# A change to a kernel

A Trainium2 kernel in raw Bass. Each change is traced through the code before it is run; then its result is given, and at the end why.

## The inputs

From the reference program:

~~~python
D_MODEL = 1024
BATCH = 1
SEQ = 512
DEPTH = 1
N_MIXERS = 4
QBLOCK = 128
NORM_EPS = 1e-6
NEG_BIG = -1e30
F32 = jnp.float32
DA_HEADS = 8
DA_HEAD_DIM = 64
DA_IN_WIDTH = 3 * DA_HEADS * 2 * DA_HEAD_DIM
NSA_HEADS = 16
NSA_KV_GROUPS = 2
NSA_HEAD_DIM = 64
NSA_QBLOCK = 64
CMP_BLOCK = 32
CMP_STRIDE = 16
CMP_HIDDEN = 256
SEL_BLOCK = 64
N_SELECT = 8
WINDOW = 512
NSA_IN_WIDTH = NSA_HEADS * NSA_HEAD_DIM + 6 * NSA_KV_GROUPS * NSA_HEAD_DIM + 3 * NSA_HEADS
GDN_HEADS = 8
GDN_HEAD_DIM = 128
GDN_CHUNK = 64
GDN_IN_WIDTH = 4 * GDN_HEADS * GDN_HEAD_DIM + 2 * GDN_HEADS
CONV_WIDTH = 4
LRU_WIDTH = D_MODEL
LRU_BLOCKS = 4
LRU_C = 8.0
N_GROUPS = 4
EXPERTS_PER_GROUP = 4
N_EXPERTS = N_GROUPS * EXPERTS_PER_GROUP
TOP_K_IN_GROUP = 2
D_EXPERT = 512
DEPTH_2 = 2
CHUNK = 64
HEAD_DIM = 64
ROPE_THETA = 10000.0
EPS = 1e-6
NEG = -1e30
A_HEADS = 8
IDX_HEADS = 4
IDX_DIM = 64
IDX_TOPK_MAX = 256
B_HEADS = 8
B_PAST_CHUNKS = 8
B_REL_CLIP = 256
C_HEADS = 8
D_HEADS = 8
D_KV_HEADS = 2
def setup_inputs(seed=0):
    out = dict(first_inputs(seed))
    for name, value in second_inputs(seed + 1).items():
        if name != "x":
            out[name + "_2"] = value
    return out
def setup_inputs(seed=0):
    import zlib
    import numpy as np
    out = dict(_drawn_inputs(seed))
    spreads = {}
    factors = {'da_q_norm': 3.175,
     'da_k_norm': 2.86,
     'da_lambda_k2': 5.115,
     'moe_b_group': 3.511,
     'moe_b_router': 16.874,
     'idx_k_ln_b_2': 45.192,
     'sinks_2': 37.552,
     'ffn_conv_b_2': 8.668,
     'norm_ffn': 3.338,
     'norm_mix_g_2': 3.858,
     'idx_k_ln_g_2': 8.0,
     'rel_bias_2': 4.61}
    for name, (base, spread) in spreads.items():
        noise = np.random.default_rng([zlib.crc32(name.encode()), seed]).standard_normal(out[name].shape)
        drawn = base * np.exp(spread * noise) if base else spread * noise
        out[name] = jnp.asarray(drawn.astype(out[name].dtype))
    for name, factor in factors.items():
        out[name] = (out[name] * factor).astype(out[name].dtype)
    return out
~~~

## The kernel

This version passes the check below. Parts that the changes do not touch are left out, as marked.

~~~python
from contextlib import ExitStack
import numpy as np
import concourse.bass as bass
from concourse import mybir
F32 = mybir.dt.float32
F32R = mybir.dt.float32r
I32 = mybir.dt.int32
U32 = mybir.dt.uint32
ALU = mybir.AluOpType
ACT = mybir.ActivationFunctionType
AX_X = mybir.AxisListType.X
P = 128
T = 512
D = 1024
DC = D // P
TT = T // P
# ... lines 17 to 97 left out
def emit_wait(eng, sem, value):
    if isinstance(value, int) and value <= 0:
        return
    eng.wait_ge(sem, value)
# ... lines 102 to 109 left out
class Stage(ExitStack):
# ... lines 111 to 113 left out
    def sem(self, name):
        s = self.nc.alloc_semaphore(f"{self.name}_{name}")
        self.sems.append(s)
        return s
    def dma_sem(self, name):
        return self.nc.alloc_semaphore(f"{self.name}_{name}")
    def __exit__(self, *exc):
        if exc[0] is None:
            nums = sorted(s.num for s in self.sems)
            first = 0
            for n in range(1, len(nums) + 1):
                if n == len(nums) or nums[n] != nums[n - 1] + 1:
                    self.nc.gpsimd.sem_clear(range(nums[first], nums[n - 1] + 1))
                    first = n
# ... lines 128 to 130 left out
class Chip:
    def __init__(self, nc, ctx, a):
        self.nc, self.ctx, self.a = nc, ctx, a
        def sb(name, shape, dt=F32):
# ... lines 135 to 144 left out
    def product(self, out, w, x, start, stop):
        (wh, wl), (xh, xl) = w, x
        mm = self.nc.tensor.matmul
        mm(out, wh, xh, start=start, stop=False)
        mm(out, wh, xl, start=False, stop=False)
        return mm(out, wl, xh, start=False, stop=stop)
# ... lines 151 to 153 left out
    def p(self, name, i=0, n=None):
        x, y = PARAMS[name]
        return self.param[:, x + i:(y if n is None else x + i + n)]
    def bank(self, i):
        return self.ps[:, i, :]
class Place:
    def __init__(self, nc, at, prefix=""):
        self.nc, self.at, self.prefix = nc, (at + 31) // 32 * 32, prefix
    def __call__(self, name, shape, dt=F32):
        n = 4
        for x in shape[1:]:
            n *= x
        t = self.nc.alloc_sbuf_tensor_at(self.prefix + name, shape, dt, offset=self.at)
        self.at += (n + 31) // 32 * 32
        return t
class Ring:
# ... lines 170 to 172 left out
        self.high = [place(f"{name}_wh{s}", [P, DC, P], F32R) for s in range(3)]
        self.low = [place(f"{name}_wl{s}", [P, DC, P], F32R) for s in range(3)]
        self.landed, self.rounded, self.split, self.used = (
            [st.sem(f"{n}{s}") for s in range(3)] for n in ("landed", "rounded", "split", "used"))
    def load(self, sp, i):
        s, n = i % 3, i // 3
        src = self.jobs[i]
        emit_wait(sp, self.split[s], n)
        sp.dma_start(self.slab[s][:, 0:src.shape[1], :], src).then_inc(self.landed[s], 16)
    def round(self, act, i):
        if i >= len(self.jobs):
            return
        s, n = i % 3, i // 3
        k = self.jobs[i].shape[1]
        act.wait_ge(self.landed[s], 16 * n + 16)
        emit_wait(act, self.used[s], n)
        self.c.nc.scalar.copy(self.high[s][:, 0:k, :], self.slab[s][:, 0:k, :]).then_inc(self.rounded[s], 1)
    def rest(self, pool, i):
        if i >= len(self.jobs):
            return
        s, n = i % 3, i // 3
        k = self.jobs[i].shape[1]
        pool.wait_ge(self.rounded[s], n + 1)
        self.c.nc.gpsimd.tensor_tensor(self.low[s][:, 0:k, :], self.slab[s][:, 0:k, :],
                                       self.high[s][:, 0:k, :].bitcast(F32), ALU.subtract).then_inc(self.split[s], 1)
# ... lines 198 to 206 left out
    def parts(self, pe, i):
        s = i % 3
        pe.wait_ge(self.split[s], i // 3 + 1)
        return self.high[s], self.low[s]
    def done(self, mm, i):
        mm.then_inc(self.used[i % 3], 1)
    def wait_used(self, eng, i):
        eng.wait_ge(self.used[i % 3], i // 3 + 1)
class Norms:
    def __init__(self, c, st, place):
        self.c = c
        self.rs, self.ssum, self.col = place("rs", [P, T]), place("ssum", [P, T]), place("rscol", [P, TT])
# ... lines 219 to 225 left out
    def low(self, dve, k, m, gain):
# ... lines 227 to 238 left out
    def high(self, act, k, m, gain):
# ... lines 240 to 242 left out
    def square(self, act, k, m, sqt):
        self.have(act, k, m)
        if m:
            emit_wait(act, self.summed, 7 * k + max(m - 2, 0))
        else:
            emit_wait(act, self.inverted, k)
# ... lines 249 to 260 left out
    def columns(self, pe, k):
        pe.wait_ge(self.inverted, k + 1)
        for tt in range(TT):
            mm = self.c.nc.tensor.matmul(self.c.ps[:, 7, 8 * tt:8 * tt + 1], self.rs[0:1, P * tt:P * tt + P],
                                         self.c.k("ones")[0:1, 0:1], start=True, stop=True)
        mm.then_inc(self.spread, 1)
    def keep_columns(self, dve, nth):
        dve.wait_ge(self.spread, nth + 1)
        self.c.nc.vector.tensor_copy(self.col[:, :], self.c.ps[:, 7, 0:8 * TT:8]).then_inc(self.col_ok, 1)
# ... lines 270 to 273 left out
ROPE, DIRECT = ("dsa", "sink"), ("rel", "forget")
FIRST = {"rel": 4, "dsa": 0, "forget": 0, "sink": 4}
class Pairs:
    def __init__(self, c, st, name, kinds, ring, j0, o0, norms, k, buf, biases, nth, select=None):
        self.c, self.kinds, self.ring, self.j0, self.o0, self.norms, self.k = c, kinds, ring, j0, o0, norms, k
# ... lines 279 to 299 stand in the diff
    def keys(kind, qt):
        return (128 * max(qt - 1, 0) if kind == "sink" else 0), 128 * (qt + 1)
# ... lines 302 to 323 left out
    def load_bias(self, sp, r):
# ... lines 325 to 327 left out
        emit_wait(sp, self.shifted, 8 * r)
# ... lines 329 to 336 left out
    def swap(self, sp, job):
        for r in range(4, 8):
            for i in self.parts(r)[:2]:
                if self.job(r, i) + 6 != job:
                    continue
                raw, swapped = self.buf["raw"], self.buf["swapped"]
                have, swap = ((self.q_raw, self.q_swap), (self.k_raw, self.k_swap))[i]
                sp.wait_ge(have, r - 3)
                emit_wait(sp, self.q_half2, r - 3 if i else r - 4)
                emit_wait(sp, self.k_half2, self.kv(r) - 4)
                for at in range(0, P, 32):
# ... lines 348 to 357 stand in the diff
    def gpsimd(self, pool):
        c, nc, ring, buf = self.c, self.c.nc, self.ring, self.buf
        def mask(r):
            kind, btile = self.kind(r), buf["btile"]
            if kind == "rel":
                pool.wait_ge(self.b_in, 16 * r + 16)
                for s in range(2):
                    d = btile[:, s, T - P:T]
                    nc.gpsimd.tensor_tensor(d, d, c.k("cmask"), ALU.add).then_inc(self.b_ok, 1)
            elif kind == "forget":
                pool.wait_ge(self.b_in, 64 * r + 64)
                for s in range(2):
                    for qt in range(TT):
                        d = btile[:, s, OFF[qt] + P * qt:OFF[qt] + P * qt + P]
                        nc.gpsimd.tensor_tensor(d, d, c.k("cband")[:, T - P:T], ALU.add).then_inc(self.b_ok, 1)
        def turn(r, i):
            swap, half2, ready = ((self.q_swap, self.q_half2, self.q_ok), (self.k_swap, self.k_half2, self.k_ok))[i]
            pool.wait_ge(swap, 64 * (r - 3))
            pool.wait_ge(ready, self.kv(r) if i else r)
# ... lines 377 to 390 stand in the diff
        o = (buf["o_high"], buf["o_low"])
        last = self.chunk(7)
        early = [i for i in range(DC) if i != last]
# ... lines 394 to 401 left out
        def turn(r, kind, g):
            for j in range(TT):
                if g:
                    pe.wait_ge(self.copied, 8 * (r - 1) + j + 1)
                for qt in range(j, min(TT, j + 2) if kind == "sink" else TT):
                    k0, _ = self.keys(kind, qt)
                    at = OFF[qt] + P * j - k0
# ... lines 409 to 415 stand in the diff
                    for g in range(2):
                        rows = slice(HD * g, HD * g + HD)
                        mm = nc.tensor.matmul(c.ps[rows, 7, P * j:T], v[:, j, rows], probT[:, g, j, P * j:T],
# ... lines 419 to 424 stand in the diff
                            rows = slice(HD * g, HD * g + HD)
                            mm = nc.tensor.matmul(c.ps[rows, 7, P * qt:P * qt + P], v[:, j, rows],
                                                  probT[:, g, j, P * qt:P * qt + P], start=(j == max(qt - 1, 0)),
                                                  stop=(j == qt))
            mm.then_inc(self.pv_done, 1)
# ... lines 430 to 439 stand in the diff
        for r in range(9):
# ... lines 441 to 449 stand in the diff
                if r == 1 and before_scores:
                    before_scores(pe)
                pe.wait_ge(self.q_ok, r)
                pe.wait_ge(self.k_ok, self.kv(r))
                scores(ka, ORDER if ka == "sink" else ORDER[:4])
            if go and r > 1:
                project(r, 0)
            if not go:
                pe.wait_ge(self.o_ok, 7)
# ... lines 459 to 464 left out
            if kv:
                project(r, 1)
            if not go:
                fill(1, early, True)
            if r == 0 and after_k:
                after_k(pe)
# ... lines 471 to 489 stand in the diff
        def finish(m, rest):
            pe.wait_ge(self.o_ok, 8)
            mm = ring.multiply(pe, self.o0 + m, c.bank(4 + m), o, [(j, j) for j in rest], False, True)
            ring.done(mm, self.o0 + m)
# ... lines 494 to 499 stand in the diff
        c, nc, ring, buf = self.c, self.c.nc, self.ring, self.buf
# ... lines 501 to 510 left out
        def copy_turned(r, kind, g):
            for j in range(TT):
                hi = min(T, P * (j + 2)) if kind == "sink" else T
                act.wait_ge(self.turned, 8 * (r - 1) + 4 * g + j + 1)
                nc.scalar.copy(probT[:, g, j, P * j:hi], c.ps[:, j, P * j:hi]).then_inc(self.copied, 1)
        def raw_out(r, i):
            ring.wait_used(act, self.job(r, i))
# ... lines 518 to 523 stand in the diff
            rope, kv = go and self.kind(r) in ROPE, go and not self.shared(r)
            if attend:
                exps(r, ka, ORDER if ka == "sink" else ORDER[:4])
            if rope:
# ... lines 528 to 533 stand in the diff
                ring.round(act, self.job(r, 0) + 3)
            if rope and kv:
# ... lines 536 to 538 left out
            if kv:
                ring.round(act, self.job(r, 1) + 3)
# ... lines 541 to 552 stand in the diff
    def vector(self, dve, after_q=None, after_k=None, last=None):
        c, nc, ring, buf, rs, col = self.c, self.c.nc, self.ring, self.buf, self.norms.rs, self.norms.col
        nmax, total, inv, esink, sink_u = (buf[n] for n in ("nmax", "total", "inv", "esink", "sink_u"))
        qT, kT, v, tmp, tmp2 = (buf[n] for n in ("qT", "kT", "v", "tmp", "tmp2"))
        def shift(r, kind, tiles, at):
            for t, (qt, s) in enumerate(tiles):
                i = COL[qt, s]
                dve.wait_ge(self.scored, 6 * (r - 1) + (6 if kind == "sink" else SCORED_AT[at + t]))
# ... lines 561 to 576 left out
        def direct(r, i):
            ring.wait_used(dve, self.job(r, i))
            emit_wait(dve, self.scored, 6 * r)
            dst = (qT, kT)[i]
            nc.vector.scalar_tensor_tensor(out=dst[:, :], in0=c.bank(4 + i), scalar=QK_SCALE if i == 0 else 1.0,
                                           in1=rs[:, :], op0=ALU.mult, op1=ALU.mult)\
              .then_inc((self.q_ok, self.k_ok)[i], 1)
        def rotated(r, i):
# ... lines 585 to 588 left out
            dve.wait_ge(self.rope_ok, 2)
            nc.vector.scalar_tensor_tensor(out=tmp[:, i, :], in0=c.bank(4 + i), scalar=QK_SCALE if i == 0 else 1.0,
                                           in1=buf["cosr"][:, :], op0=ALU.mult, op1=ALU.mult).then_inc(half, 1)
            dve.wait_ge(half, r - 3)
# ... lines 593 to 602 stand in the diff
                if ka == "dsa":
                    dve.wait_ge(self.select.marked, 6)
                if ka == "sink":
                    s0 = PARAMS["sinks"][0] + 2 * (r - 5)
                    pair = c.param[:, s0:s0 + 2]
                    nc.vector.tensor_copy(sink_u[:, :, 0], pair).then_inc(self.sink_ok, 1)
                    nc.vector.tensor_scalar(sink_u[:, :, 1], pair, -1.0, None, ALU.mult).then_inc(self.sink_ok, 1)
                    dve.wait_ge(self.sink_ok, 2 * (r - 4))
# ... lines 611 to 616 left out
                if go and not rope:
                    direct(r, 0)
                normalise(r, ka, ORDER[4:], 1)
            elif go and not rope:
                direct(r, 0)
# ... lines 622 to 628 stand in the diff
                self.select.top_keys(dve, r - 1, 0)
            if go and not rope:
# ... lines 631 to 633 left out
            if rope:
                rotated(r, 0)
                if kv:
# ... lines 637 to 647 stand in the diff
            if attend:
                dve.wait_ge(self.o_high, r)
                at = self.chunk(r - 1)
                nc.vector.tensor_tensor(buf["o_low"][:, at, :], c.bank(7), buf["o_high"][:, at, :].bitcast(F32),
                                        ALU.subtract).then_inc(self.o_ok, 1)
# ... lines 653 to 656 left out
class Back:
    def __init__(self, c, ring, j0, pieces, norms, k, gain, sqt, src, banks, done=None, base=0,
                 taps=None):
        self.c, self.ring, self.j0, self.pieces, self.norms, self.k = c, ring, j0, pieces, norms, k
        self.gain, self.sqt, self.src, self.banks, self.done, self.base = gain, sqt, src, banks, done, base
        self.taps = taps
    def job(self, m, a):
        return self.j0 + self.pieces * m + a
    def bank(self, m):
        return self.c.bank(self.banks[m % 3])
# ... lines 667 to 680 left out
    def vector(self, dve):
        for m in range(DC):
            self.ring.wait_used(dve, self.job(m, self.pieces - 1))
# ... lines 684 to 701 left out
class Up:
    def __init__(self, c, ring, layer, j0, norms, k, buf, sems):
        self.c, self.ring, self.layer, self.j0, self.norms, self.k, self.buf = c, ring, layer, j0, norms, k, buf
        self.evac, self.based, self.tap1, self.tap0, self.gated, self.multiplied, self.out_high, self.done = sems
        self.cw, self.cb = PARAMS["convw"][0] + layer * 2 * FC * 3, PARAMS["convb"][0] + layer * 2 * FC
    def weight(self, j, v, tap):
        at = self.cw + (j + v * FC) * 3 + tap
        return self.c.param[:, at:at + 1]
    def nth(self, j, v):
        return 2 * (FC * self.layer + j) + v
    def tensor(self, pe):
        c, ring = self.c, self.ring
# ... lines 714 to 730 left out
    def sum(self, j, v):
        return self.buf["acc"][:, 2 if v else j % 2, :]
    def scalar(self, act):
        c, nc, ring, hid = self.c, self.c.nc, self.ring, self.buf["hid_high"]
# ... lines 735 to 754 left out
    def vector(self, dve):
        c, nc, buf, ring, rs = self.c, self.c.nc, self.buf, self.ring, self.norms.rs
        dve.wait_ge(self.norms.inverted, self.k + 1)
        for j in range(FC):
# ... lines 759 to 775 left out
            dve.wait_ge(self.tap0, self.nth(j, 1) + 1)
            emit_wait(dve, self.done, jj - 1)
# ... lines 778 to 780 left out
            nc.vector.tensor_tensor(buf["hid_low"][:, j, :], c.bank(4 + j % 2), buf["hid_high"][:, j, :].bitcast(F32),
                                    ALU.subtract).then_inc(self.done, 1)
class Select:
    def __init__(self, c, st, ring, j0, norms, buf):
        self.c, self.ring, self.j0, self.norms, self.buf = c, ring, j0, norms, buf
        (self.w_in, self.w_high, self.w_ok, self.weighed) = (
            st.sem(f"sel_{n}") for n in ("w_in", "w_high", "w_ok", "weighed"))
    def begin(self, st, buf):
        self.buf.update(buf)
        (self.evac, self.meaned, self.step, self.sq, self.varred, self.rooted, self.rotated, self.ready, self.scored,
         self.reluded, self.accd, self.kready, self.logged, self.turned, self.taken, self.centred, self.wi_ok,
         self.half, self.scaled, self.marked) = (
             st.sem(f"sel_{n}") for n in (
# ... lines 794 to 798 left out
        c, ring, x, buf = self.c, self.ring, self.norms.x, self.buf
# ... lines 800 to 810 left out
    def tensor_weigh(self, pe):
        c, x, buf = self.c, self.norms.x, self.buf
        pe.wait_ge(self.w_ok, 1)
        for j in range(DC):
            mm = c.product(c.ps[0:4, 3, :], (buf["wwh"][:, j, :], buf["wwl"][:, j, :]),
                           (x[0][:, j, :], x[1][:, j, :]), j == 0, j == DC - 1)
# ... lines 817 to 823 stand in the diff
                                     c.k("ident")[0:4, 0:4])
        mm.then_inc(self.turned, 1)
        for m, i in enumerate((1, 2)):
            nc.tensor.matmul(c.bank(i), c.k("rot"), raw[:, i, :], start=True, stop=True).then_inc(self.rotated, 1)
        pe.wait_ge(self.norms.col_ok, 1)
# ... lines 829 to 839 left out
    def tensor_scores(self, pe):
        c, fin = self.c, self.buf["fin"]
        pe.wait_ge(self.ready, 3)
        pe.wait_ge(self.wi_ok, 1)
        for t, qt in enumerate((1, 2, 3)):
            for h in range(4):
# ... lines 846 to 848 left out
                c.nc.tensor.matmul(c.ps[:, h, 0:P * (qt + 1)], fin[hd, 1 + h // 2, P * qt:P * qt + P],
                                   fin[hd, 0, 0:P * (qt + 1)], start=True, stop=True).then_inc(self.scored, 1)
# ... lines 851 to 853 left out
        buf = self.buf
# ... lines 855 to 857 left out
        buf = self.buf
# ... lines 859 to 862 left out
        buf = self.buf
# ... lines 864 to 866 left out
        c, nc, buf = self.c, self.c.nc, self.buf
# ... lines 868 to 872 left out
        c, nc, buf = self.c, self.c.nc, self.buf
# ... lines 874 to 881 left out
        c, nc, buf, rs, ring = self.c, self.c.nc, self.buf, self.norms.rs, self.ring
# ... lines 883 to 885 left out
            nc.vector.tensor_tensor(buf["sraw"][:, i, :], c.bank(i), rs[:, :], ALU.mult).then_inc(self.evac, 1)
        dve.wait_ge(self.weighed, 1)
        nc.vector.tensor_tensor(buf["wiT"][0:4, :], c.ps[0:4, 3, :], rs[0:4, :], ALU.mult).then_inc(self.evac, 1)
    def vector_after_q(self, dve):
        c, nc, buf = self.c, self.c.nc, self.buf
        raw, tmp, fin, wi = (buf[n] for n in ("sraw", "stmp", "fin", "wi"))
# ... lines 892 to 903 left out
    def vector_after_k(self, dve):
        c, nc, buf = self.c, self.c.nc, self.buf
        raw, tmp, tmp2, fin = (buf[n] for n in ("sraw", "stmp", "stmp2", "fin"))
# ... lines 907 to 918 left out
    def vector_scores(self, dve):
        c, nc, buf = self.c, self.c.nc, self.buf
        wi, rel, selb = buf["wi"], buf["rel"], buf["selb"]
# ... lines 922 to 944 left out
        nc, buf = self.c.nc, self.buf
# ... lines 946 to 954 left out
        for _ in range(share):
# ... lines 956 to 962 left out
class Gate:
    def __init__(self, c, st, norms, buf):
        self.c, self.norms, self.buf = c, norms, buf
# ... lines 966 to 968 left out
    def load(self, sp):
        sp.dma_start(self.buf["wf"][:, :, :], self.c.a["w_forget"]).then_inc(self.w_in, 16)
# ... lines 971 to 975 left out
        buf = self.buf
# ... lines 977 to 979 left out
        buf = self.buf
# ... lines 981 to 984 left out
        c, buf, x = self.c, self.buf, self.norms.x
# ... lines 986 to 991 left out
    def scalar(self, act):
        c, nc, buf = self.c, self.c.nc, self.buf
        ab, e = buf["g_ab"], buf["g_e"]
# ... lines 995 to 1000 left out
    def vector(self, dve, k):
        c, nc, buf = self.c, self.c.nc, self.buf
        x, low, ab, one, cum = (buf[n] for n in ("g_x", "g_low", "g_ab", "g_one", "g_cum"))
# ... lines 1004 to 1021 left out
    def load(self, sp, g):
        sp.dma_start(self.c.h[:, 2 * g:2 * g + 2, :], self.c.a["xT"][:, 2 * g:2 * g + 2, :]).then_inc(self.landed[g], 16)
# ... lines 1024 to 1030 left out
        self.c, self.ring, self.norms, self.buf = c, ring, norms, buf
        self.o0 = 24
# ... lines 1033 to 1042 left out
    def job(self, r, i):
        return 3 * r + i
# ... lines 1045 to 1071 left out
        c, nc, ring, buf, x = self.c, self.c.nc, self.ring, self.buf, self.norms.x
# ... lines 1073 to 1095 left out
        def project(r, i, ready=None):
            mm = ring.multiply(pe, self.job(r, i), c.bank(4 + i), x, [(j, j) for j in range(DC)], True, True, ready)
            ring.done(mm, self.job(r, i))
# ... lines 1099 to 1108 left out
        def turn_v(r):
            pe.wait_ge(self.v_copied, r + 1)
            for j in range(TT):
                mm = nc.tensor.transpose(c.ps[:, 6, P * j:P * j + P], vT[:, P * j:P * j + P], c.k("ident"))
            mm.then_inc(self.v_turned, 1)
# ... lines 1114 to 1173 left out
        c, nc, ring, buf = self.c, self.c.nc, self.ring, self.buf
# ... lines 1175 to 1230 left out
        c, nc, buf = self.c, self.c.nc, self.buf
# ... lines 1232 to 1240 left out
        nc, buf = self.c.nc, self.buf
# ... lines 1242 to 1248 left out
        c, nc, ring, buf, rs, col = self.c, self.c.nc, self.ring, self.buf, self.norms.rs, self.norms.col
# ... lines 1250 to 1338 left out
        self.c, self.ring, self.norms, self.buf, self.experts = c, ring, norms, buf, experts
        self.j0 = 24
# ... lines 1341 to 1344 left out
    def bank(self, m):
        return self.c.bank(4 + m % 3)
    def store(self, sp):
        sp.wait_ge(self.rowed, 8)
        for tt in range(TT):
# ... lines 1350 to 1354 left out
        c, nc, ring, buf = self.c, self.c.nc, self.ring, self.buf
        xw, wr = buf["xw"], buf["wr"]
        def chunk(i, rows=True):
            pe.wait_ge(self.whole_ok, i + 1)
            nc.tensor.matmul(c.ps[0:20, 2, :], wr[:, i, :], xw[:, i, :], start=(i == 0), stop=(i == DC - 1))\
              .then_inc(self.logits, 1)
            if rows:
                turn(i)
# ... lines 1363 to 1378 left out
        chunk(7, rows=False)
        pe.wait_ge(self.norms.summed, 14)
        for tt in range(TT):
# ... lines 1382 to 1385 left out
        for tt in range(TT):
# ... lines 1387 to 1391 left out
        c, nc, ring, buf, norms = self.c, self.c.nc, self.ring, self.buf, self.norms
# ... lines 1393 to 1426 left out
        self.c, self.out, self.buf, self.listed = c, out, buf, listed
# ... lines 1428 to 1431 left out
    def load(self, sp):
        c, a, buf = self.c, self.c.a, self.buf
        sp.dma_start(buf["wr"][:, :, :], a["w_route"]).then_inc(self.out.w_in, 16)
        sp.dma_start(buf["rec"][:, :, :, :], a["rec"]).then_inc(self.rec_in, 16)
        sp.dma_start(c.slots[:, 24, :], a["empty"][0:P, :]).then_inc(self.rec_in, 16)
# ... lines 1437 to 1441 left out
        c, buf = self.c, self.buf
# ... lines 1443 to 1459 left out
        nc, buf = self.c.nc, self.buf
# ... lines 1461 to 1464 left out
        c, nc, buf = self.c, self.c.nc, self.buf
# ... lines 1466 to 1469 left out
        first = c.k("first")
# ... lines 1471 to 1522 left out
        for tt in range(TT):
# ... lines 1524 to 1547 left out
        c, nc, buf = self.c, self.c.nc, self.buf
# ... lines 1549 to 1551 left out
        for tt in range(TT):
            nc.vector.tensor_scalar(C[:, tt, :], c.k("iota"), dst[:, tt:tt + 1], None, ALU.is_equal)\
                .then_inc(self.found2, 1)
        for tt in range(TT):
# ... lines 1556 to 1559 left out
        c, nc, buf = self.c, self.c.nc, self.buf
# ... lines 1561 to 1575 left out
        self.c, self.buf, self.route, self.ring, self.ring_job = c, buf, route, ring, ring_job
# ... lines 1577 to 1591 left out
    def last(self, eng):
        return eng.value_load(self.c.tiles[0:1, 24:25], min_val=PAIRS // P - 1, max_val=MAX_TILES - 1)
    def nth(self, i, k, end=False):
# ... lines 1595 to 1597 left out
    def buffer(self, i, k, end=False):
        return (k if isinstance(i, int) and i == 0 else (k - 8 if end else k) + 2) % RING
    def parted(self, i, k, end=False):
# ... lines 1601 to 1605 left out
    def rest(self, dve, i, k, end=False):
        b = self.buffer(i, k, end)
        dve.wait_ge(self.rounded, self.nth(i, k, end) + 1)
        self.c.nc.vector.tensor_tensor(self.buf["wl"][b][:, :], self.piece(k), self.buf["wh"][b][:, :].bitcast(F32),
                                       ALU.subtract).then_inc(self.split, 1)
    def round(self, act, i, k, end=False):
        if k % 2 == 0:
            act.wait_ge(self.w_in[k // 2], 16 * i + (0 if k >= 8 else 16))
        emit_wait(act, self.used, self.nth(i, k, end) - RING + 1)
        self.c.nc.scalar.copy(self.buf["wh"][self.buffer(i, k, end)][:, :], self.piece(k)).then_inc(self.rounded, 1)
# ... lines 1616 to 1622 left out
    def load(self, sp, i, first, before, expert=None):
        a, slabs = self.c.a, self.slabs
        e = expert
        if e is None:
            e = sp.value_load(self.c.tiles[0:1, bass.ds(i, 1)], min_val=0, max_val=N_EXP - 1)
        x = first // 4
        src = a[("w_gate", "w_up", "w_down")[x]]
        for k in (first, first + 2):
            if before is not None:
                for j in (k, k + 1):
                    wait_apart(sp, *self.parted(before, j), self.passed_sp)
            n = slabs["gud"[x]].shape[1] // 2
            at = slice(n * (k - first) // 2, n * (k - first) // 2 + n)
            rows = src[e:e + 1, :, at] if isinstance(e, int) else src[bass.ds(e, 1), :, at]
            sp.dma_start(slabs["gud"[x]][:, at, :], rows.rearrange("a p k m -> (a p) k m")).then_inc(self.w_in[k // 2], 16)
# ... lines 1638 to 1647 left out
        repeat(sp, self.count(sp), body, peel=2)
# ... lines 1649 to 1654 left out
        for tt in range(TT):
# ... lines 1656 to 1662 left out
        c, nc, buf = self.c, self.c.nc, self.buf
# ... lines 1664 to 1707 left out
        c, nc, buf = self.c, self.c.nc, self.buf
        xT, hT, hh, xg, high, low = (buf[n] for n in ("xT", "hT", "hh", "xg", "wh", "wl"))
# ... lines 1710 to 1731 left out
        def down(i, at, end=False):
# ... lines 1733 to 1769 left out
        down(n, n, end=True)
        pe.wait_ge(self.hot, 2 * TT)
        for some in (range(5), range(5, DC)):
# ... lines 1773 to 1785 left out
                    mm = nc.tensor.matmul(c.ps[:, DEALT[m], P * tt:P * tt + P], buf["sum"][0][:, tt, P * m:P * m + P],
                                          c.k("ident"), start=False, stop=(tt == TT - 1))
# ... lines 1788 to 1792 left out
        c, nc, buf = self.c, self.c.nc, self.buf
# ... lines 1794 to 1851 left out
        c, nc, buf = self.c, self.c.nc, self.buf
# ... lines 1853 to 1900 left out
            nc.vector.tensor_tensor(buf["sum"][0][:, tt, :], buf["sum"][0][:, tt, :], buf["sum"][1][:, tt, :], ALU.add)\
# ... lines 1902 to 1911 left out
def first_half(c, ring, at, mem, after, select):
    nc, a = c.nc, c.a
    with Stage(nc, "one") as st:
        norms = FirstNorms(c, st, Place(nc, mem["norms"], "one_"))
        base = mem["free"]
        buf = {}
        p = Place(nc, base, "one_")
        for n, shape, dt in (("o_high", [P, DC, T], F32R), ("o_low", [P, DC, T], F32R), ("qT", [P, T], F32),
                             ("kT", [P, T], F32), ("vT", [P, T], F32), ("v", [P, TT, P], F32),
                             ("raw", [P, 2, T], F32), ("tmp", [P, 2, T], F32), ("prob", [P, 2, PW], F32),
                             ("probT", [P, TT, T], F32), ("btile", [P, 2, T], F32), ("oraw", [P, T], F32),
                             ("osq", [P, T], F32)):
# ... lines 1924 to 1927 left out
        high, low = [], []
# ... lines 1929 to 1981 left out
        with nc.Block("one") as block:
            @block.sync
            def _(sp):
# ... lines 1985 to 2012 left out
            def _(pool):
# ... lines 2014 to 2021 left out
            def _(pe):
# ... lines 2023 to 2029 left out
            def _(act):
# ... lines 2031 to 2057 left out
            def _(dve):
# ... lines 2059 to 2084 left out
def second_half(c, ring, at, mem, norms, select):
    nc, a = c.nc, c.a
    with Stage(nc, "two") as st:
        sem = st.sem
        wf, base = mem["wf"], mem["free"]
        ab = {}
        p = Place(nc, base)
        for n, shape, dt in (("o_high", [P, DC, T], F32R), ("o_low", [P, DC, T], F32R), ("qT", [P, T], F32),
# ... lines 2093 to 2096 left out
                             ("nmax", [P, 8], F32), ("total", [P, 8], F32), ("inv", [P, 8], F32),
                             ("esink", [P, 8], F32), ("sink_u", [P, 2, 2], F32), ("sqt", [P, 2, T], F32)):
# ... lines 2099 to 2107 stand in the diff
        for n in ("g_x", "g_ab", "g_e", "g_one", "g_cum", "g_low"):
            ab[n] = p(n, [8, T])
        ab.update(wf)
        fb = {}
        p = Place(nc, base)
# ... lines 2113 to 2118 left out
        scaled, out_sem = sem("scaled"), sem("out")
        up_sems = [sem(n) for n in ("evac", "based", "tap1", "tap0", "gated", "multiplied", "out_high", "done")]
        done, taps = up_sems[-1], up_sems[3]
# ... lines 2122 to 2126 left out
        att = [Pairs(c, st, "even", ("rel", "dsa"), ring, at["a0"], at["o0"], norms, 0, ab, rel_bias, 0,
                     select=select),
# ... lines 2129 to 2135 left out
        with nc.Block("two") as block:
            @block.sync
            def _(sp):
# ... lines 2139 to 2154 left out
            def _(pool):
# ... lines 2156 to 2165 left out
            def _(pe):
# ... lines 2167 to 2181 left out
            def _(act):
# ... lines 2183 to 2197 left out
            def _(dve):
# ... lines 2199 to 2215 left out
def build(nc, a):
    with ExitStack() as ctx:
# ... lines 2218 to 2223 left out
        keep.at = mem["x"] + 2 * 4 * DC * T
        def chunks(w, n):
# ... lines 2226 to 2231 stand in the diff
            return [w[j, :, v] for j in range(FC) for v in range(2)]
# ... lines 2233 to 2241 stand in the diff
            jobs += more
        with Stage(nc, "weights") as st:
            ring = Ring(c, st, keep, "ring", jobs)
            mem["free"] = keep.at
            norms = Norms(c, st, Place(nc, mem["norms"], "two_"))
            select = Select(c, st, ring, at["idx"], norms, mem["ww"])
# ... lines 2248 to 2250 left out
def pack(inputs):
# ... lines 2252 to 2254 left out
    def fm(w):
        k, m = w.shape
        return np.ascontiguousarray(w.reshape(k // P, P, m // P, P).transpose(2, 1, 0, 3))
    def mv(w):
        k, m = w.shape
# ... lines 2260 to 2265 stand in the diff
    def put(name, value):
        x, y = PARAMS[name]
# ... lines 2268 to 2286 left out
    we, wo = i["even_w_in_2"][0], i["odd_w_in_2"][0]
    ki = we[:, 1792:1856]
    ug = i["ffn_w_up_2"]
    out = {
        "xT": np.ascontiguousarray(i["x"][0].T.reshape(DC, P, T).transpose(1, 0, 2)),
        "params": par, "consts": consts, "alibi": alibi, "rec": rec, "empty": empty,
        "relE": np.ascontiguousarray(i["rel_bias_2"][0][:, np.clip(511 - np.arange(640), -256, 256) + 256]),
        "w_da": qkv(wd[:, 0:1024], wd[:, 1024:2048], wd[:, 2048:3072]),
        "w_da_out": fm(i["da_w_out"][0]),
        "w_route": mv(np.concatenate([i["moe_w_group"][0], i["moe_w_router"][0]], axis=1)),
# ... lines 2297 to 2308 stand in the diff
    }
    for layer in range(2):
        f = fm(ug[layer])
        out[f"w_ff_up{layer}"] = np.ascontiguousarray(np.stack([f[:FC], f[FC:]], axis=2))
# ... lines 2313 to 2331 left out
~~~

## The check

Each version is built for the chip and then run in the instruction-level simulator with its race detector on. The run must end, and the outputs must be finite and agree with the reference within bounds. A version can fail by a data race, a semaphore race, a deadlock, NaN or inf, wrong values, a read of memory that it has not written, or a refusal by the build. The simulator fills memory that was never written with NaN and refuses most reads of bytes that still belong to an earlier tile. The race detector takes semaphore waits and drains, with what follows from them, as order. Queue order serves between TensorE's matmuls and transposes, except in the row-tile case below; on another engine it does not order a compute instruction's write after an earlier compute instruction's read, whatever the distance. It also counts as data races, when nothing orders them, two engines on one PSUM bank and 32-partition quadrant, reads included; two matmuls from different row tiles of one tiling mode into one bank and quadrant; and two Pool instructions in which different Q7 cores both read or both write the same 16 partitions, the cores being counted from each operand's start partition. A wait on an engine's compute instruction covers its earlier compute instructions. Most reads of SBUF or PSUM bytes last written under another tensor's name are refused, padding included.

## Change 1, to the kernel above

~~~diff
--- before.py
+++ after.py
@@ -279,21 +279,27 @@
         self.buf, self.biases, self.nth, self.select = buf, biases, nth, select
         names = ("b_in", "b_ok", "q_raw", "k_raw", "q_swap", "k_swap", "q_half", "k_half", "q_half2", "k_half2",
                  "q_ok", "k_ok", "v_ok", "scored", "shifted", "expd", "inv_ok", "inv2_ok", "normed", "turned",
-                 "copied", "pv_done", "o_high", "o_ok", "sink_ok", "v_copied", "v_turned", "rope_ok")
+                 "copied", "pv_done", "o_high", "o_ok", "sink_ok", "v_copied", "v_turned", "rope_ok", "v_all", "v_out")
         (self.b_in, self.b_ok, self.q_raw, self.k_raw, self.q_swap, self.k_swap, self.q_half, self.k_half,
          self.q_half2, self.k_half2, self.q_ok, self.k_ok, self.v_ok, self.scored, self.shifted, self.expd,
          self.inv_ok, self.inv2_ok, self.normed, self.turned, self.copied, self.pv_done, self.o_high, self.o_ok,
-         self.sink_ok, self.v_copied, self.v_turned, self.rope_ok) = (st.sem(f"{name}_{n}") for n in names)
+         self.sink_ok, self.v_copied, self.v_turned, self.rope_ok, self.v_all, self.v_out) = (st.sem(f"{name}_{n}") for n in names)
+        self.v_of = buf["v_of"]
     def kind(self, r):
         return self.kinds[r // 4]
     def shared(self, r):
         return r < 8 and self.kind(r) == "sink" and r % 4 > 0
     def parts(self, r):
-        return (0,) if self.shared(r) else (0, 1, 2)
+        if r < 8 and self.kind(r) == "sink":
+            return (0,) if self.shared(r) else (0, 1, 2)
+        return (0, 1) if r < 8 else (0, 1, 2)
+    def vjobs(self, g):
+        return self.j0 + (0 if self.select and g == 0 else 6 if self.select else 2)
     def kv(self, r):
         return sum(not self.shared(n) for n in range(r))
     def job(self, r, i):
-        return self.j0 + sum(len(self.parts(n)) for n in range(r)) + i
+        early = 4 if self.select else 0
+        return self.j0 + early + (4 if r else 0) + sum(len(self.parts(n)) for n in range(r)) + i
     def chunk(self, r):
         return FIRST[self.kind(r)] + r % 4
     @staticmethod
@@ -348,10 +354,12 @@
                     to = at + 32 if at % 64 == 0 else at - 32
                     sp.dma_start(swapped[to:to + 32, :], raw[at:at + 32, i, :]).then_inc(swap, 16)
     def sync(self, sp, before_bias=None):
+        at = self.j0 + 3
         for r in range(1, 9):
-            for i in self.parts(r):
-                self.swap(sp, self.job(r, i))
-                self.ring.load(sp, self.job(r, i))
+            while at <= self.job(r, self.parts(r)[-1]):
+                self.swap(sp, at)
+                self.ring.load(sp, at)
+                at += 1
             if r == 1 and before_bias:
                 before_bias(sp)
             self.load_bias(sp, r - 1)
@@ -377,14 +385,20 @@
             pool.wait_ge(self.rope_ok, 2)
             nc.gpsimd.tensor_tensor(buf["tmp2"][:, i, :], buf["swapped"][:, :], buf["sinr"][:, :], ALU.mult)\
               .then_inc(half2, 1)
+        def rest_v(g):
+            for n in range(4):
+                ring.rest(pool, self.vjobs(g) + n + 3)
+        if self.select:
+            rest_v(0)
         for r in range(8):
             rope = self.kind(r) in ROPE
             for i in self.parts(r):
-                if i == 2:
-                    mask(r)
                 ring.rest(pool, self.job(r, i) + 3)
                 if rope and i < 2:
                     turn(r, i)
+            if r == 0:
+                rest_v(1)
+            mask(r)
     def tensor(self, pe, after_q=None, after_k=None, after_v=None, turned_v=None, before_scores=None):
         c, nc, ring, buf, x = self.c, self.c.nc, self.ring, self.buf, self.norms.x
         qT, kT, vT, v, raw, prob, probT = (buf[n] for n in ("qT", "kT", "vT", "v", "raw", "prob", "probT"))
@@ -409,7 +423,11 @@
                     mm = nc.tensor.transpose(c.ps[:, j, P * qt:P * qt + P], prob[:, g, at:at + P], c.k("ident"))
                 mm.then_inc(self.turned, 1)
         def values(r, kind):
-            pe.wait_ge(self.v_ok, self.kv(r))
+            if kind == "sink":
+                pe.wait_ge(self.v_ok, 1)
+            else:
+                pe.wait_ge(self.v_all, 8 if kind == "dsa" else 4)
+                v = self.v_of[self.chunk(r - 1)]
             if kind != "sink":
                 for j in range(TT):
                     pe.wait_ge(self.copied, 8 * (r - 1) + 4 + j + 1)
@@ -419,6 +437,7 @@
                                               start=(j == 0), stop=(j == TT - 1))
             else:
                 pe.wait_ge(self.copied, 8 * r)
+                v = buf["v"]
                 for qt in range(TT):
                     for j in range(max(qt - 1, 0), qt + 1):
                         for g in range(2):
@@ -430,10 +449,26 @@
         def project(r, i, ready=None):
             mm = ring.multiply(pe, self.job(r, i), c.bank(4 + i), x, [(j, j) for j in range(DC)], True, True, ready)
             ring.done(mm, self.job(r, i))
+        def project_v(g):
+            for n in range(4):
+                high, low = ring.parts(pe, self.vjobs(g) + n)
+                w = [t.rearrange("p (a b) m -> p a (b m)", a=2) for t in (high, low)]
+                for tt in range(TT):
+                    if n == 0 and g and tt > 1:
+                        pe.wait_ge((self.q_ok, self.k_ok)[tt - 2], 1)
+                    if n == 0 and g and tt == 1 and self.select:
+                        pe.wait_ge(self.select.wi_ok, 1)
+                    for a in range(2):
+                        mm = c.product(c.bank(self.v_banks(g)[tt]),
+                                       [h[:, 2 * n + a, P * tt:P * tt + P] for h in x], [t[:, a, :] for t in w],
+                                       n == 0 and a == 0, n == 3 and a == 1)
+                    if n == 3 and tt < TT - 1:
+                        mm.then_inc(self.v_out, 1)
+                ring.done(mm, self.vjobs(g) + n)
         def fill(m, some, start):
             ring.multiply(pe, self.o0 + m, c.bank(4 + m), o, [(j, j) for j in some], start, False)
-        def turn_v(r):
-            pe.wait_ge(self.v_copied, r + 1)
+        def turn_v():
+            pe.wait_ge(self.v_copied, 1)
             for j in range(TT):
                 mm = nc.tensor.transpose(c.ps[:, 6, P * j:P * j + P], vT[:, P * j:P * j + P], c.k("ident"))
             mm.then_inc(self.v_turned, 1)
@@ -441,9 +476,15 @@
             attend, go = r > 0, r < 8
             ka = self.kind(r - 1) if attend else None
             kv = go and not self.shared(r)
+            if r == 0 and self.select:
+                self.norms.columns(pe, self.k)
+                pe.wait_ge(self.norms.col_ok, self.nth + 1)
+                project_v(0)
+            if r == 0:
+                emit_wait(pe, self.v_all, 4 if self.select else 0)
             if go and r <= 1:
                 emit_wait(pe, self.q_ok, r)
-                project(r, 0, None if r else self.x_ready)
+                project(r, 0, None if r or self.select else self.x_ready)
                 if r == 0 and after_q:
                     after_q(pe)
             if attend:
@@ -471,19 +512,20 @@
             if attend:
                 pe.wait_ge(self.normed, 8 * r)
                 turn(r, ka, 0)
-            if kv:
-                emit_wait(pe, self.v_ok, r)
+            if r == 0:
+                project_v(1)
+                if after_v:
+                    after_v(pe)
+            if go and 2 in self.parts(r):
                 project(r, 2)
-                if r == 0 and after_v:
-                    after_v(pe)
-            if not go:
-                pe.wait_ge(self.v_ok, self.kv(8))
             if attend:
                 turn(r, ka, 1)
                 values(r, ka)
-            if kv:
-                turn_v(r)
-                if r == 0 and turned_v:
+            if go and 2 in self.parts(r):
+                turn_v()
+            if r == 0:
+                pe.wait_ge(self.v_all, 8 if self.select else 4)
+                if turned_v:
                     turned_v(pe)
         half = len(early) // 2 + 1
         fill(2, early[:half], True)
@@ -494,6 +536,8 @@
         finish(0, [last])
         finish(1, [last])
         finish(2, early[half:] + [last])
+    def v_banks(self, g):
+        return (6, 3, 4, 5) if g else (4, 5, 6, 7)
     def x_ready(self, pe, j):
         pe.wait_ge(self.norms.xlow, 8 * self.k + j + 1)
     def scalar(self, act, first=None, middle=None, last=None):
@@ -518,6 +562,9 @@
             emit_wait(act, (self.q_ok, self.k_ok)[i], r)
             nc.scalar.activation(raw[:, i, :], c.bank(4 + i), ACT.Copy, scale=QK_SCALE if i == 0 else 1.0)\
               .then_inc((self.q_raw, self.k_raw)[i], 1)
+        def round_v(g):
+            for n in range(4):
+                ring.round(act, self.vjobs(g) + n + 3)
         for r in range(9):
             attend, go = r > 0, r < 8
             ka = self.kind(r - 1) if attend else None
@@ -528,6 +575,8 @@
                 raw_out(r, 0)
             if attend and ka != "sink":
                 exps(r, ka, ORDER[4:])
+            if r == 0 and self.select:
+                round_v(0)
             if r == 0 and first:
                 first(act)
             if go:
@@ -541,12 +590,14 @@
             if attend:
                 copy_turned(r, ka, 0)
                 copy_turned(r, ka, 1)
-            if kv:
+            if r == 0:
+                round_v(1)
+                if last:
+                    last(act)
+            if go and 2 in self.parts(r):
                 ring.wait_used(act, self.job(r, 2))
                 nc.scalar.copy(vT[:, :], c.bank(6)).then_inc(self.v_copied, 1)
                 ring.round(act, self.job(r, 2) + 3)
-                if r == 0 and last:
-                    last(act)
             if attend:
                 act.wait_ge(self.pv_done, r)
                 nc.scalar.copy(buf["o_high"][:, self.chunk(r - 1), :], c.bank(7)).then_inc(self.o_high, 1)
@@ -593,10 +644,25 @@
             dve.wait_ge(half2, r - 3)
             emit_wait(dve, self.scored, 6 * r)
             nc.vector.tensor_tensor(dst[:, :], tmp[:, i, :], tmp2[:, i, :], ALU.add).then_inc(ok, 1)
+        def values_out(g):
+            dve.wait_ge(self.norms.col_ok, self.nth + 1)
+            kind = self.kinds[1] if self.select and g else self.kinds[0]
+            first = FIRST[kind]
+            for tt in range(TT):
+                if tt < TT - 1:
+                    dve.wait_ge(self.v_out, 3 * (g if self.select else 0) + tt + 1)
+                else:
+                    ring.wait_used(dve, self.vjobs(g) + 3)
+                nc.vector.tensor_scalar(buf["v_all"][:, first:first + 4, P * tt:P * tt + P],
+                                        c.bank(self.v_banks(g)[tt]).rearrange("p (j e) -> p j e", j=4),
+                                        col[:, tt:tt + 1], None, ALU.mult).then_inc(self.v_all, 1)
         for r in range(9):
             attend, go = r > 0, r < 8
             ka = self.kind(r - 1) if attend else None
             rope, kv = go and self.kind(r) in ROPE, go and not self.shared(r)
+            if r == 0 and self.select:
+                self.norms.keep_columns(dve, self.nth)
+                values_out(0)
             if attend:
                 if ka in DIRECT:
                     dve.wait_ge(self.b_ok, (2 if ka == "rel" else 8) * r)
@@ -622,7 +688,8 @@
             if r == 0:
                 for n, t in (("cos", "cosr"), ("sin", "sinr")):
                     nc.vector.tensor_tensor(buf[t][:, :], c.k(n), rs[:, :], ALU.mult).then_inc(self.rope_ok, 1)
-                self.norms.keep_columns(dve, self.nth)
+                if not self.select:
+                    self.norms.keep_columns(dve, self.nth)
                 if after_q:
                     after_q(dve)
             if self.select and 0 < r < 5:
@@ -637,11 +704,10 @@
                     rotated(r, 1)
             if self.select and 0 < r < 5:
                 self.select.top_keys(dve, r - 1, 1)
-            if kv:
-                dve.wait_ge(self.v_turned, r + 1)
-                emit_wait(dve, self.pv_done, r)
-                if r == 0:
-                    dve.wait_ge(self.norms.col_ok, self.nth + 1)
+            if r == 0:
+                values_out(1)
+            if go and 2 in self.parts(r):
+                dve.wait_ge(self.v_turned, 1)
                 nc.vector.tensor_tensor(v[:, :, :], c.bank(6).rearrange("p (a e) -> p a e", a=TT),
                                         col[:, :].unsqueeze(2).broadcast_to([P, TT, P]), ALU.mult)\
                   .then_inc(self.v_ok, 1)
@@ -817,7 +883,6 @@
         mm.then_inc(self.weighed, 1)
     def tensor_after_q(self, pe):
         c, nc, raw = self.c, self.c.nc, self.buf["sraw"]
-        self.norms.columns(pe, 0)
         pe.wait_ge(self.evac, 4)
         for tt in range(TT):
             mm = nc.tensor.transpose(c.ps[:, 3, 8 * tt:8 * tt + 4], self.buf["wiT"][0:4, P * tt:P * tt + P],
@@ -2099,9 +2164,13 @@
             ab[n] = p(n, shape, dt)
         top = p.at
         p = Place(nc, base)
-        for n, shape, dt in (("sraw", [P, 3, T], F32), ("stmp", [P, 3, T], F32), ("stmp2", [P, T], F32),
-                             ("fin", [P, 3, T], F32), ("wiT", [4, T], F32), ("wi", [P, TT, 4], F32)):
+        for n, shape, dt in (("sraw", [P, 3, T], F32), ("stmp", [P, 3, T], F32), ("stmp2", [P, T], F32)):
             ab[n] = p(n, shape, dt)
+        p = Place(nc, base + 40960)
+        for n, shape, dt in (("fin", [P, 3, T], F32), ("wiT", [4, T], F32), ("wi", [P, TT, 4], F32)):
+            ab[n] = p(n, shape, dt)
+        ab["v_all"] = Place(nc, base + 16384)("v_all", [P, DC, T])
+        ab["v_of"] = [ab["v_all"][:, m, :].rearrange("p (a e) -> p a e", a=TT) for m in range(DC)]
         p = Place(nc, base + 32768 + 8192 + 12288 + 10240)
         ab["rel"] = p("rel", [P, 2, 4, T])
         p = Place(nc, base)
@@ -2226,6 +2295,8 @@
             return [w[m] for m in range(n)]
         def heads(w, n=4):
             return [w[r, i] for r in range(n) for i in range(3)]
+        def some(w, first, end):
+            return [w[r, i] for r in range(first, end) for i in range(2)]
         def thirds(w):
             return [w[m, :, lo:hi] for m in range(DC) for lo, hi in ((0, 8), (8, 15), (15, 22))]
         def pairs(w):
@@ -2233,9 +2304,11 @@
         jobs, at = [], {}
         for name, more in (("da", heads(a["w_da"], 8)), ("o", chunks(a["w_da_out"], DC)),
                            ("idx", [a["w_idx"][i] for i in (2, 0, 1)]),
-                           ("a0", heads(a["w_rel"]) + heads(a["w_dsa"])), ("o0", chunks(a["w_even_out"], DC)),
+                           ("a0", chunks(a["w_rel_v"], 4) + some(a["w_rel"], 0, 1) + chunks(a["w_dsa_v"], 4)
+                            + some(a["w_rel"], 1, 4) + some(a["w_dsa"], 0, 4)), ("o0", chunks(a["w_even_out"], DC)),
                            ("u0", pairs(a["w_ff_up0"])), ("d0", thirds(a["w_ff_down0"])),
-                           ("a1", heads(a["w_fgt"]) + [a["w_snk"][i] for i in (0, 4, 5, 1, 2, 3)]),
+                           ("a1", some(a["w_fgt"], 0, 1) + chunks(a["w_fgt_v"], 4) + some(a["w_fgt"], 1, 4)
+                            + [a["w_snk"][i] for i in (0, 4, 5, 1, 2, 3)]),
                            ("o1", chunks(a["w_odd_out"], DC)), ("u1", pairs(a["w_ff_up1"])),
                            ("d1", thirds(a["w_ff_down1"]))):
             at[name] = len(jobs)
@@ -2260,6 +2333,10 @@
         return np.ascontiguousarray(w.reshape(k // P, P, m).transpose(1, 0, 2))
     def qkv(q, k, v):
         return np.ascontiguousarray(np.stack([fm(q), fm(k), fm(v)], axis=1))
+    def qk(q, k):
+        return np.ascontiguousarray(np.stack([fm(q), fm(k)], axis=1))
+    def byk(w):
+        return np.ascontiguousarray(mv(w).reshape(P, 4, 2 * w.shape[1]).transpose(1, 0, 2).reshape(4, P, DC, P))
     def by_group(w):
         return w.reshape(-1, 2, 4, HD).transpose(0, 2, 1, 3).reshape(-1, 8 * HD)
     par = np.zeros((P, N_PARAM), np.float32)
@@ -2297,12 +2374,12 @@
         "w_gate": np.ascontiguousarray(i["moe_w_gate"][0].reshape(N_EXP, DC, P, D_EXP).transpose(0, 2, 1, 3)),
         "w_up": np.ascontiguousarray(i["moe_w_up"][0].reshape(N_EXP, DC, P, D_EXP).transpose(0, 2, 1, 3)),
         "w_down": np.ascontiguousarray(i["moe_w_down"][0].reshape(N_EXP, 4, P, D).transpose(0, 2, 1, 3)),
-        "w_dsa": qkv(we[:, 0:512], we[:, 512:1024], we[:, 1024:1536]),
+        "w_dsa": qk(we[:, 0:512], we[:, 512:1024]), "w_dsa_v": byk(we[:, 1024:1536]),
         "w_idx": fm(np.concatenate([we[:, 1536:1792], ki, ki], axis=1)),
         "w_idxw": mv(we[:, 1856:1860]),
-        "w_rel": qkv(we[:, 1860:2372], we[:, 2372:2884], we[:, 2884:3396]),
+        "w_rel": qk(we[:, 1860:2372], we[:, 2372:2884]), "w_rel_v": byk(we[:, 2884:3396]),
         "w_even_out": fm(i["even_w_out_2"][0]),
-        "w_fgt": qkv(wo[:, 0:512], wo[:, 512:1024], wo[:, 1024:1536]),
+        "w_fgt": qk(wo[:, 0:512], wo[:, 512:1024]), "w_fgt_v": byk(wo[:, 1024:1536]),
         "w_forget": mv(wo[:, 1536:1544]),
         "w_snk": fm(np.concatenate([by_group(wo[:, 1544:2056]), wo[:, 2056:2312]], axis=1)),
         "w_odd_out": fm(np.concatenate([i["odd_w_out_2"][0][:512], by_group(i["odd_w_out_2"][0][512:].T).T])),
~~~

### Trace

1. Hunks in order.
   - `Pairs.__init__` adds semaphores `v_all`, `v_out`. `parts`, `vjobs` and `job` renumber the ring jobs.
   - `sync` walks jobs with a counter `at`.
   - `gpsimd` adds `rest_v` and calls `mask(r)` after the parts.
   - `tensor`: `values` takes V from `v_of`. `project_v` uses banks 4,5,6,7 (g=0) or 6,3,4,5 (g=1). `turn_v` remains for sink only.
   - `scalar` adds `round_v`. `vector` adds `values_out`, and `keep_columns` moves earlier for the even pair.
   - `Select` loses its `columns` call.
   - Placement: `fin`, `wiT`, `wi` go to base+40960 and `v_all` to base+16384.
   - `build` and `pack` get the new job lists and weight layouts.

2. Do job numbers match the list? Even: rel V is 0..3 and `some(rel,0,1)` is 4,5. dsa V is 6..9, rel 1..3 is 10..15 and dsa is 16..23. `job(0,0)`=4, `job(1,0)`=4+4+2=10, `job(7,1)`=23, `vjobs`=0 and 6. Odd: fgt 0,1, V 2..5, `job(1,0)`=6, `job(4,0)`=4+4+8=12-4+4=12 needs a recount in step 3.

3. Correction for odd: `early`=0, so `job(4,0)`=0+4+8=12. The list is 2+4+6=12 jobs before sink, which agrees. Sink uses 12,13,14 then 15,16,17. `parts(8)` guards r<8 and gives (0,1,2), so the last load is `job(8,2)`: 26 even (o0+2), 20 odd (o0+2). Closed.

4. Does each job get rounded and split once? Even pool: `rest_v(0)` 3..6, r=0 7,8, `rest_v(1)` 9..12, r=1 13,14, last 26. Odd: 3,4, then 5..8, then 9. `round_v` on ScalarE follows the same sequence. Each round waits `used` of the job three before, which `project_v` signals with `ring.done`.

5. Do loads that now follow `load_bias` block anything? In `sync`, r=1 loads up to `job(1,1)` (11 even, 7 odd). `before_bias` and `load_bias(0)` follow, and r=2 loads 12 or 8. ScalarE at r=0 runs `round_v(1)`, whose last trip rounds `vjobs(1)+6`, which is 12 or 8. So ScalarE needs a load behind `before_bias` before it reaches `last(act)`. If the odd pair's `before_bias` waited for gate values that `last` produces, this would be a cycle. The hook assignments are in lines left out, so nothing printed shows the cycle. It stays a risk.

6. Middle trip, r=2: ScalarE rounds `job(2,1)+3`=16 even, `job(4,0)`, loaded after `load_bias(2)`, which waits `shifted` 16. ScalarE's `exps(..., ORDER[4:])` of that round comes before this rounding, and the vector queue's shifts do not need job 16. Closed.

7. Swaps: `job(r,i)+6` now spans three dsa rounds. For r=4, i=0 the trigger is 22; the load of 21 needs split 18, and the pool has done `rest(19)` before `turn(4,0)`. For i=1 it is 23; load 22 needs split 19, done. For r=5, i=0 it is 24; load 23 needs split 20, done before `turn(4,1)`. The last trigger is 29=o0+5; the caller's loads past `job(8,2)` are not shown. The old odd pair already had its last trigger at o0+5 (job 17, o0=18, trigger 23). In the old sink rounds the first swap already stood behind `load_bias(6)`, so non-DIRECT kinds must skip its wait; dsa's version of that line is hidden.

8. PSUM banks. Even: `columns` writes bank 7 and the PE waits `col_ok` before `project_v(0)` uses it. It then waits `v_all` 4 before bank 4 is reused. In `project_v(1)`, bank 6 is covered by that wait, bank 3 by `wi_ok`, and banks 4 and 5 by `q_ok` and `k_ok` at 1. Before `turned_v`, the PE waits `v_all` 8, so bank 3 may be rewritten. For odd, `v_all` 4 plays that part. Each bank's chain starts only at n=0,a=0, so chains in four banks do not clear each other; the Trainium skill's PSUM page limits a `first_mm` clear to one bank.

9. Counts: `v_out` rises 3 per group. VectorE waits 3g+tt+1 for even (1..3, 4..6) and tt+1 for odd; the fourth tile waits `used`. `v_all` reaches 4, then 8. `values` asks 4 for rel, 8 for dsa, 4 for forget. Group 0 even is rel, slots 4..7 by FIRST; dsa and forget are 0..3.

10. Data layout: `byk` packs [P,8,512] as four [P,8,128] slabs. `rearrange` to [P,2,512] gives chunk 2n+a with its 512 output columns, and `x` token slices are the stationary side. The output is [tokens, 4 pairs × 128], written into `v_all[:, first+j, 128tt..]` and viewed as `p a e`. The values are right. `v` is assigned in both branches of `values` before use.

11. Is `v_all` overwritten? It spans base+16384..32768, the bytes of `o_low`, if `o_low` follows `o_high` as listed. `o_low` chunk `chunk(r-1)` is written after `o_high` r, which follows `pv_done` r, after `values` read that same chunk. Other chunks stay intact, and `fill` reads `o_low` only after `o_ok`. `sraw`, `stmp`, `stmp2` end at 14336 and the gate's six arrays at 12288, both below 16384.

12. `fin` at 40960..47104, `wiT` to 49152, `wi` to 49216 fall where `raw`, `tmp`, `tmp2` plausibly lie. These are first written at r=4. ScalarE's `raw_out` waits `used` of a later PE job, and `wi` is read on VectorE before `q_ok` 4 reaches the pool. `v` ends at 40960 by the listed order. `rel` starts at 63488.

13. Removed waits: `v_ok` r before bank 6 and `pv_done` before `v`. `v` is now written once, at sink r=4, and bank 6 was last read before `v_all`. `fill(2)` in bank 6 follows `v_all` 8 (even) or the `v_ok` 1 wait in sink's `values`.

14. The counts, banks and aliasing all close on printed lines. The riskiest new access is `v_all` over `o_low`, closed by `dve.wait_ge(self.o_high, r)` behind `pv_done`. The residual danger is the hook order of step 5, a hang, which no printed line establishes. The forecast is a pass.

Verdict before the run: it passes the check (chance of passing: 66 in 100).

### Result

The version passed the check.

## Why change 1 passed

A near version read memory that it had not written, or went out of bounds:

~~~text
RuntimeError: Attempt to read data for sbuf tensor v_of4_4601 (id: 166) accessed memory that's potentially conflicting with
  - v_all_4596 (line 166, 
~~~

From that version to this one:

~~~diff
--- before.py
+++ after.py
@@ -2171,5 +2171,5 @@
             ab[n] = p(n, shape, dt)
         ab["v_all"] = Place(nc, base + 16384)("v_all", [P, DC, T])
-        ab["v_of"] = [Place(nc, base + 16384 + 4 * T * m)(f"v_of{m}", [P, TT, P]) for m in range(DC)]
+        ab["v_of"] = [ab["v_all"][:, m, :].rearrange("p (a e) -> p a e", a=TT) for m in range(DC)]
         p = Place(nc, base + 32768 + 8192 + 12288 + 10240)
         ab["rel"] = p("rel", [P, 2, 4, T])
~~~

The easiest place to break is the name under which V is read. `values_out` writes `buf["v_all"][:, first:first + 4, ...]`, and `values` reads `self.v_of[self.chunk(r - 1)]`. The line that keeps this right is `ab["v_of"] = [ab["v_all"][:, m, :].rearrange("p (a e) -> p a e", a=TT) ...]`: each entry is a view of `v_all`, so writer and reader share one tensor.

The near version differs only there. It placed eight tensors `v_of{m}` at `base + 16384 + 4 * T * m`, 2048 bytes apart, on the same bytes. The bytes are equal, but the check refuses most reads of bytes last written under another name, this one among them. Its message names the read of `v_of4` against `v_all`. Index 4 fits the first attention round: its kind is "rel", and `FIRST["rel"]` is 4. The rule comes from the check's text and the message, not from a skill page.

The second risk is that `v_all`, 16384 bytes from offset 16384, appears by the listed order to lie on `o_low`. A chunk of `o_low` is written after `dve.wait_ge(self.o_high, r)`. ScalarE makes that increment after `act.wait_ge(self.pv_done, r)`, when `values` has read the same chunk. Other chunks stay untouched.

On a chip. No chip run of this version is shown, and a pass in the simulator leaves that open.

The trace in hindsight. The forecast was right. No step's conclusion proved false here, but step 2 writes a false sum and step 14 overstates: it says the aliasing closes on printed lines, while step 12 takes the placement order from lines left out. Steps 10 and 11 carried most of it: step 10 has V written to `v_all` and "viewed as `p a e`", and step 11 orders the overlap with `o_low`. Neither tested the view against the rule on tensor names, the point the near run exposes. Step 2's sum for `job(4,0)`, 4+4+8=12, is wrong (it is 16, and `early` is 0 for the odd pair); step 3 corrects it: 0+4+8=12. The pass settles step 5's doubt about a hang through the hook order, and step 7's about the hidden wait in `load_bias`, for the simulator. Steps 5, 7 and 12 rest partly on left-out lines: hooks, the caller's loads, and the placement order in `second_half`.

To carry over. When a change lets one buffer be written whole and read in parts, check that the reading handles are views of the written tensor; under this check, most reads through a separate tensor placed at the same bytes are refused even when every offset agrees.
